# A change to a kernel

A Trainium2 kernel in Tile. Each change is traced through the code before it is run; then its result is given, and at the end why.

## The inputs

From the reference program:

~~~python
D_MODEL = 2048
BATCH = 1
SEQ = 256
DEPTH = 2
GRID_W = 64
POOL_WINDOWS = (2, 4, 8, 16)
POOL_GROUPS = 4
POOL_GROUP_W = D_MODEL // 16
POOL_W = POOL_GROUPS * POOL_GROUP_W
ATT_HEAD_DIM = 128
ATT_HEADS = (D_MODEL - POOL_W) // ATT_HEAD_DIM
ATT_KV_HEADS = 4
ATT_GROUP = ATT_HEADS // ATT_KV_HEADS
Q_W = ATT_HEADS * ATT_HEAD_DIM
KV_W = ATT_KV_HEADS * ATT_HEAD_DIM
Q_BLOCK = 128
ROPE_THETA = 10000.0
AB_IN_W = POOL_W + Q_W + 2 * KV_W
AB_OUT_W = POOL_W + Q_W
MLSTM_HEADS = 8
MLSTM_HEAD_DIM = D_MODEL // MLSTM_HEADS
MLSTM_W = MLSTM_HEADS * MLSTM_HEAD_DIM
MLSTM_CHUNK = 64
C_IN_W = 4 * MLSTM_W + 4 * MLSTM_HEADS
FORGET_BIAS = 3.0
D_FF = 5632
CONV_WIDTH = 3
NORM_EPS = 1e-6
kernel_name = "hybrid_pool_gqa_mlstm_convffn_encoder"
_drawn_inputs = setup_inputs
def setup_inputs(seed: int = 0) -> dict:
    key = jax.random.key(seed)
    ks = jax.random.split(key, 20)
    n_even = (DEPTH + 1) // 2
    n_odd = DEPTH // 2
    f32 = jnp.float32
    def dense(k, shape, fan_in):
        return jax.random.normal(k, shape, f32) * (fan_in ** -0.5)
    def gain(k, shape):
        return 1.0 + 0.02 * jax.random.normal(k, shape, f32)
    x = jax.random.normal(ks[0], (BATCH, SEQ, D_MODEL), f32)
    norm_mix = gain(ks[1], (DEPTH, D_MODEL))
    norm_ffn = gain(ks[2], (DEPTH, D_MODEL))
    w_in_ab = dense(ks[3], (n_even, D_MODEL, AB_IN_W), D_MODEL)
    pool_w = dense(ks[4], (n_even, POOL_GROUPS, POOL_GROUP_W, POOL_GROUP_W), POOL_GROUP_W)
    pool_scale = gain(ks[5], (n_even, POOL_W))
    q_norm = gain(ks[6], (n_even, ATT_HEAD_DIM))
    k_norm = gain(ks[7], (n_even, ATT_HEAD_DIM))
    w_out_ab = dense(ks[8], (n_even, AB_OUT_W, D_MODEL), AB_OUT_W)
    w_in_c = dense(ks[9], (n_odd, D_MODEL, C_IN_W), D_MODEL)
    gate_base = jnp.array([0.0, FORGET_BIAS, 0.0, FORGET_BIAS], f32)[None, :, None]
    b_gate_c = (gate_base + 0.1 * jax.random.normal(ks[10], (n_odd, 4, MLSTM_HEADS), f32)).reshape(
        n_odd, 4 * MLSTM_HEADS
    )
    h_norm_c = gain(ks[11], (n_odd, MLSTM_W))
    w_out_c = dense(ks[12], (n_odd, MLSTM_W, D_MODEL), MLSTM_W)
    w_up = dense(ks[13], (DEPTH, D_MODEL, 2 * D_FF), D_MODEL)
    conv_w = dense(ks[14], (DEPTH, CONV_WIDTH, 2 * D_FF), CONV_WIDTH)
    conv_b = 0.02 * jax.random.normal(ks[15], (DEPTH, 2 * D_FF), f32)
    w_down = dense(ks[16], (DEPTH, D_FF, D_MODEL), D_FF)
    return {
        "x": x,
        "norm_mix": norm_mix,
        "norm_ffn": norm_ffn,
        "w_in_ab": w_in_ab,
        "pool_w": pool_w,
        "pool_scale": pool_scale,
        "q_norm": q_norm,
        "k_norm": k_norm,
        "w_out_ab": w_out_ab,
        "w_in_c": w_in_c,
        "b_gate_c": b_gate_c,
        "h_norm_c": h_norm_c,
        "w_out_c": w_out_c,
        "w_up": w_up,
        "conv_w": conv_w,
        "conv_b": conv_b,
        "w_down": w_down,
    }
def setup_inputs(seed=0):
    import zlib
    import numpy as np
    out = dict(_drawn_inputs(seed))
    spreads = {}
    factors = {'pool_scale': 4.151,
     'q_norm': 8.0,
     'k_norm': 8.0,
     'h_norm_c': 23.05,
     'norm_ffn': 3.138,
     'conv_b': 3.208}
    for name, (base, spread) in spreads.items():
        noise = np.random.default_rng([zlib.crc32(name.encode()), seed]).standard_normal(out[name].shape)
        drawn = base * np.exp(spread * noise) if base else spread * noise
        out[name] = jnp.asarray(drawn.astype(out[name].dtype))
    for name, factor in factors.items():
        out[name] = (out[name] * factor).astype(out[name].dtype)
    return out
~~~

## The kernel

This version passes the check below. Parts that the changes do not touch are left out, as marked.

~~~python
from contextlib import ExitStack
import numpy as np
import concourse.bass as bass
import concourse.tile as tile
from concourse import mybir
from concourse._compat import with_exitstack
F32 = mybir.dt.float32
F32R = mybir.dt.float32r
AF = mybir.ActivationFunctionType
ALU = mybir.AluOpType
AX = mybir.AxisListType
PSUM = bass.MemoryType.PSUM
P = 128
D = 2048
S = 256
KT = D // P
GRID_W = 64
THETA = 10000.0
EPS = 1e-6
HD = 128
HEADS = 12
KVH = 4
GROUP = HEADS // KVH
WINDOWS = (2, 4, 8, 16)
MH = 8
MD = 256
DFF = 5632
FT = DFF // P
FCH = [8, 8, 8, 8, 8, 4]
CH = 8
NEG = -1.0e30
ATT_PARTS = [[4 + h for h in range(8)], [0, 1, 2, 3], [4 + h for h in range(8, 12)]]
ML_PARTS = [list(range(12)), list(range(12, 16))]
C_GAIN = 0
C_ID = 64
C_ONE = C_ID + P
C_CONV = C_ONE + P
C_PSC = C_CONV + 2 * 88 * 4
C_HN = C_PSC + 4
NC_ALL = C_HN + 16
A_QN = 0
A_COS = A_QN + 512
A_PW = A_COS + 512
A_INV = A_PW + 512
NC_ATT = A_INV + 1024
M_MSK = 0
M_BG = M_MSK + 512
NC_ML = M_BG + 32
class Stream:
    def __init__(self, nc, wpool, spool, srcs, load_ahead, split_ahead):
        self.nc, self.wpool, self.spool, self.srcs = nc, wpool, spool, srcs
        self.la, self.sa = load_ahead, split_ahead
        self.w, self.hl = {}, {}
        self.n_load = self.n_split = self.at = 0
    def _load(self):
        i = self.n_load
        w = self.wpool.tile([P, CH * P], F32, tag="w", name=f"w{i}")
        self.nc.sync.dma_start(w, self.srcs[i])
        self.w[i] = w
        self.n_load += 1
    def _split(self):
        i = self.n_split
        w = self.w.pop(i)
        hl = self.spool.tile([P, 2, CH * P], F32R, tag="hl", name=f"hl{i}")
        self.nc.scalar.copy(hl[:, 0, :], w)
        self.nc.vector.tensor_sub(hl[:, 1, :], w, hl[:, 0, :].bitcast(F32))
        self.hl[i] = hl
        self.n_split += 1
    def ahead(self, i):
        n = len(self.srcs)
        while self.n_load < min(n, i + self.la + 1):
            if self.n_load >= self.n_split + self.la - self.sa + 1:
                self._split()
            self._load()
        while self.n_split < min(n, i + self.sa + 1):
            self._split()
    def next(self):
        i = self.at
        self.ahead(i)
        self.at += 1
        return self.hl.pop(i)
@with_exitstack
def trunk(ctx: ExitStack, tc: tile.TileContext, xT, call, catt, cml, wgate, weights, out):
    nc = tc.nc
    v, a, g, pe = nc.vector, nc.scalar, nc.gpsimd, nc.tensor
    def pool(name, bufs, **kw):
        return ctx.enter_context(tc.tile_pool(name=name, bufs=bufs, **kw))
    cp = pool("const", 1)
    xp = pool("xres", 1)
    actp = pool("act", 1)
    wp = pool("wraw", 6)
    sp = pool("wsplit", 4)
    smp = pool("small", 2)
    mmp = pool("mm", 2, space=PSUM)
    psp = pool("ps", 4, space=PSUM)
    cst = cp.tile([P, NC_ALL], F32, tag="call", name="cst")
    a.dma_start(cst[:, :C_CONV], call[:, :C_CONV])
    x = xp.tile([P, KT, S], F32, tag="x", name="x")
    st = Stream(nc, wp, sp, weights, 5, 2)
    for i in range(4):
        nc.sync.dma_start(x[:, 4 * i : 4 * i + 4, :], xT[:, 4 * i : 4 * i + 4, :])
        st.n_load < 3 and st._load()
    a.dma_start(cst[:, C_CONV:], call[:, C_CONV:])
    ident = cst[:, C_ID : C_ID + P]
    ones = cst[:, C_ONE : C_ONE + P]
    def gain(n, k):
        c = C_GAIN + n * KT + k
        return cst[:, c : c + 1]
    def mm(out_, lhsT, rhs, start, stop):
        pe.matmul(out_, lhsT, rhs, start=start, stop=stop, skip_group_check=True)
    def rsqrt(ss, n, scale, name):
        t = smp.tile([P, n], F32, tag=f"rv{n}", name=f"rv_{name}")
        v.tensor_scalar(t, ss, scale, EPS, ALU.mult, ALU.add)
        y = smp.tile([P, n], F32, tag=f"ry{n}", name=f"ry_{name}")
        g.tensor_tensor(y, t, mhalf[:, :n], ALU.pow)
        e = smp.tile([P, n], F32, tag=f"re{n}", name=f"re_{name}")
        v.tensor_mul(e, y, y)
        v.tensor_mul(e, e, t)
        v.tensor_scalar(e, e, -0.5, 1.5, ALU.mult, ALU.add)
        v.tensor_mul(e, e, y)
        return e
    mhalf = cp.tile([P, 8], F32, tag="mhalf", name="mhalf")
    v.memset(mhalf, -0.5)
    class Norm:
        def __init__(self, n):
            self.n = n
            self.xx = actp.tile([P, KT, 2, S], F32R, tag="A", name=f"xx{n}")
            self.acc = smp.tile([P, S], F32, tag="acc", name=f"acc{n}")
            self.done = 0
        def add(self, k, cnt):
            n = self.n
            for j in range(k, k + cnt):
                a.activation(self.xx[:, j, 0, :], x[:, j, :], AF.Copy, scale=gain(n, j))
                v.scalar_tensor_tensor(
                    self.xx[:, j, 1, :], x[:, j, :], gain(n, j),
                    self.xx[:, j, 0, :].bitcast(F32), ALU.mult, ALU.subtract)
                if self.done == 0:
                    a.activation(self.acc, x[:, j, :], AF.Square)
                else:
                    sq = smp.tile([P, S], F32, tag="sq", name=f"sq{n}_{j}")
                    a.activation(sq, x[:, j, :], AF.Square)
                    g.tensor_add(self.acc, self.acc, sq)
                self.done += 1
        def finish(self):
            n = self.n
            pt = psp.tile([P, 512], F32, tag="ps", name=f"nps{n}")
            for t in range(2):
                mm(pt[:, t : t + 1], self.acc[:, t * P : t * P + P], ones[:, 0:1], True, True)
            self.rcol = rsqrt(pt[:, 0:2], 2, 1.0 / D, f"n{n}")
            dg = smp.tile([P, 2, P], F32, tag="sq", name=f"dg{n}")
            for t in range(2):
                v.tensor_scalar_mul(dg[:, t, :], ident, self.rcol[:, t : t + 1])
            pr = psp.tile([P, 512], F32, tag="ps", name=f"npr{n}")
            mm(pr[:, 0:S], ones, dg.rearrange("p a b -> p (a b)"), True, True)
            self.R = smp.tile([P, S], F32, tag="R", name=f"R{n}")
            v.tensor_copy(self.R, pr[:, 0:S])
    def stat_group(act, kts, name):
        ps = mmp.tile([P, 2, 2, S], F32, tag="mm", name=name)
        stat_part(ps, act, kts, True, True)
        return ps
    def stat_part(ps, act, kts, first, last):
        n = len(kts)
        hl = None
        for i, k in enumerate(kts):
            if i % 4 == 0:
                hl = st.next()
            src = act(k)
            for m in range(2):
                c = ((i % 4) * 2 + m) * P
                mm(ps[:, m].rearrange("p a b -> p (a b)"), hl[:, 0, c : c + P],
                   src.rearrange("p a b -> p (a b)"), first and i == 0, False)
                mm(ps[:, m, 1, :], hl[:, 1, c : c + P], src[:, 0, :], False, last and i == n - 1)
    def mov_group(act, name):
        ps = mmp.tile([P, 2, 512], F32, tag="mm", name=name)
        hl = None
        for k in range(KT):
            if k % 2 == 0:
                hl = st.next()
            src = act(k)
            c = (k % 2) * 512
            for t in range(2):
                xh, xl = src[:, 0, t * P : t * P + P], src[:, 1, t * P : t * P + P]
                mm(ps[:, t, :], xh, hl[:, 0, c : c + 512], k == 0, False)
                mm(ps[:, t, :], xh, hl[:, 1, c : c + 512], False, False)
                mm(ps[:, t, :], xl, hl[:, 0, c : c + 512], False, k == KT - 1)
        return ps
    def gather(tp, ps, name):
        tb = tp.tile([P, 2, S], F32, tag="tb", name=f"tb_{name}")
        a.copy(tb, ps[:, :, 1, :])
        v.tensor_add(tb, ps[:, :, 0, :], tb)
        return tb
    def bc(ap, n):
        return ap.unsqueeze(1).to_broadcast([ap.shape[0], n, ap.shape[1]])
    def out_proj(cat, norm, tp, name, parts):
        pss = [mmp.tile([P, 2, 2, S], F32, tag="mm", name=f"op{name}_{i}") for i in range(2)]
        for i, kts in enumerate(parts):
            for ps in pss:
                stat_part(ps, cat, kts, i == 0, i == len(parts) - 1)
        for d2 in range(KT // 2):
            ps = pss[d2] if d2 < 2 else stat_group(cat, sum(parts, []), f"op{name}_{d2}")
            u = gather(tp, ps, f"op{name}_{d2}")
            xs = x[:, 2 * d2 : 2 * d2 + 2, :]
            g.tensor_add(xs, xs, u)
            norm.add(2 * d2, 2)
    def attention_layer(norm, nxt):
        with ExitStack() as es:
            def lp(name, bufs):
                return es.enter_context(tc.tile_pool(name=name, bufs=bufs, reuse_waits="tile"))
            kp, tp, t1p = lp("att_c", 1), lp("att_t", 2), lp("att_1", 1)
            kc = tp.tile([P, A_PW], F32, tag="rot", name="katt")
            a.dma_start(kc, catt[:, :A_PW])
            catb = [actp.tile([P, 8, 2, S], F32R, tag=f"B{i}", name=f"cat{i}") for i in range(2)]
            def cat(k):
                return catb[k // 8][:, k % 8]
            tab = kp.tile([P, 4, 2, P], F32, tag="tab", name="tab")
            for i in range(4):
                gn = kc[:, A_QN + i * P : A_QN + (i + 1) * P]
                tr = kc[:, A_COS + (i % 2) * 2 * P : A_COS + (i % 2 + 1) * 2 * P]
                g.tensor_mul(tab[:, i], tr.rearrange("p (t d) -> p t d", t=2), bc(gn, 2))
            def block(ps, ti, dst, name):
                rot = tp.tile([P, 2, 512], F32, tag="rot", name=f"rot_{name}")
                for t in range(2):
                    q0 = tp.tile([P, 512], F32, tag="q0", name=f"q0_{name}{t}")
                    a.activation(q0, ps[:, t, :], AF.Copy, scale=norm.rcol[:, t : t + 1])
                    sq = t1p.tile([P, 512], F32, tag="qsq", name=f"qsq_{name}{t}")
                    g.tensor_mul(sq, q0, q0)
                    ss = smp.tile([P, 4], F32, tag="qss", name=f"qss_{name}{t}")
                    v.tensor_reduce(ss, sq.rearrange("p (h d) -> p h d", h=4), AX.X, ALU.add)
                    rq = rsqrt(ss, 4, 1.0 / HD, f"q{name}{t}")
                    t2 = t1p.tile([P, 512], F32, tag="qt2", name=f"qt2_{name}{t}")
                    q4 = q0.rearrange("p (h a b c) -> p h a b c", h=4, a=2, b=2)
                    o4 = t2.rearrange("p (h a b c) -> p h a b c", h=4, a=2, b=2)
                    gs = tab[:, ti + 1, t].rearrange("p (a b c) -> p a b c", a=2, b=2)
                    for b in range(2):
                        gb = gs[:, :, b, :].unsqueeze(1).to_broadcast([P, 4, 2, 32])
                        v.tensor_mul(o4[:, :, :, b, :], q4[:, :, :, 1 - b, :], gb)
                    r = rot[:, t, :]
                    g.tensor_mul(r.rearrange("p (h d) -> p h d", h=4),
                                 q0.rearrange("p (h d) -> p h d", h=4), bc(tab[:, ti, t], 4))
                    g.tensor_add(r, r, t2)
                    r4 = r.rearrange("p (h d) -> p h d", h=4)
                    v.tensor_mul(r4, r4, rq.unsqueeze(2).to_broadcast([P, 4, P]))
                for h2 in range(2):
                    tr = psp.tile([P, 2, S], F32, tag="ps", name=f"tr_{name}{h2}")
                    for h in range(2):
                        for t in range(2):
                            c = (2 * h2 + h) * P
                            pe.transpose(tr[:, h, t * P : t * P + P], rot[:, t, c : c + P], ident)
                    d = dst(h2)
                    a.copy(d[:, 0], tr)
                    v.tensor_sub(d[:, 1], tr, d[:, 0].bitcast(F32))
            def head(h, qt, hh, kt, vt):
                kv = h // GROUP
                sc = psp.tile([P, 2, S], F32, tag="ps", name=f"sc{h}")
                for t in range(2):
                    q_h = qt[:, 0, hh, t * P : t * P + P]
                    q_l = qt[:, 1, hh, t * P : t * P + P]
                    mm(sc[:, t, :], q_h, kt[:, 0, kv, :], t == 0, False)
                    mm(sc[:, t, :], q_h, kt[:, 1, kv, :], False, False)
                    mm(sc[:, t, :], q_l, kt[:, 0, kv, :], False, t == 1)
                scale = HD ** -0.5
                mx = smp.tile([P, 2], F32, tag="mx", name=f"mx{h}")
                v.tensor_reduce(mx, sc, AX.X, ALU.max)
                v.tensor_scalar_mul(mx, mx, -scale)
                pr = tp.tile([P, 2, S], F32, tag="pr", name=f"pr{h}")
                sm = smp.tile([P, 2], F32, tag="sm", name=f"sm{h}")
                for t in range(2):
                    a.activation(pr[:, t, :], sc[:, t, :], AF.Exp, bias=mx[:, t : t + 1], scale=scale,
                                 accum_out=sm[:, t : t + 1])
                v.reciprocal(sm, sm)
                for t in range(2):
                    v.tensor_scalar_mul(pr[:, t, :], pr[:, t, :], sm[:, t : t + 1])
                tr = psp.tile([P, 2, S], F32, tag="ps", name=f"ptr{h}")
                for s_ in range(2):
                    for t in range(2):
                        pe.transpose(tr[:, s_, t * P : t * P + P], pr[:, t, s_ * P : s_ * P + P], ident)
                pt = tp.tile([P, 2, 2, S], F32R, tag="pt", name=f"pt{h}")
                a.copy(pt[:, 0], tr)
                v.tensor_sub(pt[:, 1], tr, pt[:, 0].bitcast(F32))
                ov = psp.tile([P, 2, S], F32, tag="ps", name=f"ov{h}")
                for s_ in range(2):
                    v_h = vt[:, 0, s_, kv * P : kv * P + P]
                    v_l = vt[:, 1, s_, kv * P : kv * P + P]
                    mm(ov[:, 0, :], v_h, pt[:, 0, s_, :], s_ == 0, False)
                    mm(ov[:, 0, :], v_h, pt[:, 1, s_, :], False, False)
                    mm(ov[:, 0, :], v_l, pt[:, 0, s_, :], False, s_ == 1)
                c = cat(4 + h)
                a.copy(c[:, 0, :], ov[:, 0, :])
                v.tensor_sub(c[:, 1, :], ov[:, 0, :], c[:, 0, :].bitcast(F32))
            def xx(k):
                return norm.xx[:, k]
            ps = mov_group(xx, "kproj")
            norm.finish()
            kt = kp.tile([P, 2, 4, S], F32R, tag="kt", name="kt")
            block(ps, 2, lambda h2: kt[:, :, 2 * h2 : 2 * h2 + 2, :], "k")
            vt = kp.tile([P, 2, 2, 512], F32R, tag="vt", name="vt")
            for qb in range(3):
                ps = mov_group(xx, f"qproj{qb}")
                qt = [tp.tile([P, 2, 2, S], F32R, tag="qt", name=f"qt{qb}{i}") for i in range(2)]
                block(ps, 0, lambda h2: qt[h2], f"q{qb}")
                if qb == 0:
                    ps = mov_group(xx, "vproj")
                    vf = tp.tile([P, 2, 512], F32, tag="rot", name="vf")
                    for t in range(2):
                        a.activation(vf[:, t, :], ps[:, t, :], AF.Copy, scale=norm.rcol[:, t : t + 1])
                    a.copy(vt[:, 0], vf)
                    v.tensor_sub(vt[:, 1], vf, vt[:, 0].bitcast(F32))
                for hh in range(4):
                    head(qb * 4 + hh, qt[hh // 2], hh % 2, kt, vt)
            pw = tp.tile([P, 4, P], F32, tag="rot", name="pw")
            a.dma_start(pw.rearrange("p g d -> p (g d)"), catt[:, A_PW : A_PW + 512])
            inv = tp.tile([P, 4, S], F32, tag="rot", name="inv")
            a.dma_start(inv.rearrange("p g d -> p (g d)"), catt[:, A_INV:])
            for g2 in range(2):
                ps = stat_group(xx, list(range(KT)), f"pool{g2}")
                u = gather(tp, ps, f"pool{g2}")
                v.tensor_mul(u, u, bc(norm.R, 2))
                py = psp.tile([P, 2, S], F32, tag="ps", name=f"py{g2}")
                for j in range(2):
                    gi = 2 * g2 + j
                    w = WINDOWS[gi]
                    pad = tp.tile([P, S + 16], F32, tag="q0", name=f"pad{gi}")
                    v.memset(pad, 0.0)
                    v.tensor_copy(pad[:, 8 : 8 + S], u[:, j, :])
                    n, ln = 1, S + 16
                    cur = pad
                    while n < w:
                        nx = t1p.tile([P, S + 16], F32, tag=("qsq", "qt2")[n.bit_length() % 2], name=f"w{gi}_{n}")
                        ln -= n
                        v.tensor_add(nx[:, :ln], cur[:, :ln], cur[:, n : n + ln])
                        cur, n = nx, 2 * n
                    o = 8 - w // 2
                    ms = tp.tile([P, S], F32, tag="pr", name=f"ms{gi}")
                    v.tensor_mul(ms, cur[:, o : o + S], inv[:, gi])
                    v.tensor_sub(ms, ms, u[:, j, :])
                    mm(py[:, j, :], pw[:, gi, :], ms, True, True)
                    ys = tp.tile([P, S], F32, tag="pr", name=f"ys{gi}")
                    a.activation(ys, py[:, j, :], AF.Copy, scale=cst[:, C_PSC + gi : C_PSC + gi + 1])
                    c = cat(gi)
                    a.copy(c[:, 0, :], ys)
                    v.tensor_sub(c[:, 1, :], ys, c[:, 0, :].bitcast(F32))
            out_proj(cat, nxt, tp, "0", ATT_PARTS)
    def mlstm_layer(norm, nxt):
        with ExitStack() as es:
            def lp(name, bufs):
                return es.enter_context(tc.tile_pool(name=name, bufs=bufs, reuse_waits="tile"))
            kp, tp, t1p = lp("ml_c", 1), lp("ml_t", 2), lp("ml_1", 1)
            kc = kp.tile([P, NC_ML], F32, tag="kc", name="kml")
            a.dma_start(kc, cml)
            wgf = t1p.tile([P, KT, 32], F32, tag="vf", name="wgf")
            a.dma_start(wgf, wgate)
            wg = t1p.tile([P, KT, 2, 32], F32R, tag="at", name="wg")
            a.copy(wg[:, :, 0, :], wgf)
            v.tensor_sub(wg[:, :, 1, :], wgf, wg[:, :, 0, :].bitcast(F32))
            identr = kp.tile([P, P], F32R, tag="identr", name="identr")
            a.copy(identr, ident)
            catb = [actp.tile([P, 8, 2, S], F32R, tag=f"B{i}", name=f"mcat{i}") for i in range(2)]
            def cat(k):
                return catb[k // 8][:, k % 8]
            def xx(k):
                return norm.xx[:, k]
            def gates():
                ps = psp.tile([P, 2, 2, 32], F32, tag="ps", name="gps")
# ... lines 364 to 371 left out
                gb = kp.tile([P, 2, 32], F32, tag="gb", name="gb")
                a.copy(gb, ps[:, :, 1, :])
                v.tensor_add(gb, ps[:, :, 0, :], gb)
                gp = kp.tile([P, 2, 2, 40], F32, tag="gp", name="gp")
# ... lines 376 to 384 left out
                rows = psp.tile([P, 2, S], F32, tag="ps", name="rows")
# ... lines 386 to 390 left out
                Q = slice(0, 40)
                ra = t1p.tile([40, 4, S], F32, tag="vf", name="rows_a")
                rb = t1p.tile([40, 4, S], F32, tag="at", name="rows_b")
# ... lines 394 to 409 left out
                gr = kp.tile([40, 2, S], F32R, tag="gr", name="gr")
                a.copy(gr[:, 0], gg)
                v.tensor_sub(gr[:, 1], gg, gr[:, 0].bitcast(F32))
                cols = psp.tile([P, 2, 2, 40], F32, tag="ps", name="cols")
# ... lines 414 to 418 left out
                mc = kp.tile([P, 2, 8, 2, 2], F32, tag="mc", name="mc")
# ... lines 420 to 424 left out
            def scaled(ps, name, scale, hl):
                u = gather(tp, ps, name)
                v.scalar_tensor_tensor(u, u, scale, bc(norm.R, 2), ALU.mult, ALU.mult)
                if not hl:
                    return u
                r = tp.tile([P, 2, 2, S], F32R, tag=name[0] + "hl", name=f"hl_{name}")
                a.copy(r[:, 0], u)
                v.tensor_sub(r[:, 1], u, r[:, 0].bitcast(F32))
                return r
# ... lines 434 to 439 left out
            def scores(h, q, kk, gr, mc):
                G = psp.tile([P, 2, S], F32, tag="ps", name=f"G{h}")
# ... lines 442 to 446 left out
                arg = t1p.tile([P, 6 * P], F32, tag="arg", name=f"arg{h}")
# ... lines 448 to 451 left out
                qk = psp.tile([P, 2, S], F32, tag="ps", name=f"qk{h}")
# ... lines 453 to 458 left out
                den = smp.tile([P, 4], F32, tag="den", name=f"den{h}")
# ... lines 460 to 462 left out
                r = smp.tile([P, 4], F32, tag="denr", name=f"denr{h}")
# ... lines 464 to 466 left out
                A = t1p.tile([P, 2, S], F32, tag="Amat", name=f"A{h}")
# ... lines 468 to 472 left out
                tr = psp.tile([P, 2, S], F32, tag="ps", name=f"atr{h}")
# ... lines 474 to 476 left out
                at = t1p.tile([P, 2, 2, S], F32R, tag="at", name=f"at{h}")
# ... lines 478 to 480 left out
            def values(h, at, vt, hh):
                av = psp.tile([P, 2, MD], F32, tag="ps", name=f"av{h}")
# ... lines 483 to 489 left out
                ss = smp.tile([P, 2], F32, tag="hss", name=f"hss{h}")
                hn = t1p.tile([P, 2, MD], F32, tag="hn", name=f"hn{h}")
# ... lines 492 to 497 left out
            def gated(h, hn, og):
                tr = psp.tile([P, 2, S], F32, tag="ps", name=f"htr{h}")
                for e in range(2):
                    for t in range(2):
                        pe.transpose(tr[:, e, t * P : t * P + P], hn[:, t, e * P : e * P + P], ident)
                y = t1p.tile([P, 2, S], F32, tag="y", name=f"y{h}")
                for e in range(2):
                    c = C_HN + 2 * h + e
                    v.scalar_tensor_tensor(y[:, e, :], tr[:, e, :], cst[:, c : c + 1], og[:, e, :],
                                           ALU.mult, ALU.mult)
                dst = catb[h // 4][:, (2 * h) % 8 : (2 * h) % 8 + 2]
                a.copy(dst[:, :, 0, :], y)
                v.tensor_sub(dst[:, :, 1, :], y, dst[:, :, 0, :].bitcast(F32))
            gr = mc = None
            for hp in range(MH // 2):
                ps = mov_group(xx, f"mv{hp}")
                if hp == 0:
                    norm.finish()
                vf = t1p.tile([P, 2, 512], F32, tag="vf", name=f"mvf{hp}")
                for t in range(2):
                    a.activation(vf[:, t, :], ps[:, t, :], AF.Copy, scale=norm.rcol[:, t : t + 1])
                vt = t1p.tile([P, 2, 2, 512], F32R, tag="vt", name=f"mvt{hp}")
                a.copy(vt[:, 0], vf)
                v.tensor_sub(vt[:, 1], vf, vt[:, 0].bitcast(F32))
                if hp == 0:
                    gr, mc = gates()
                for hh in range(2):
                    h = 2 * hp + hh
                    q = scaled(stat_group(xx, list(range(KT)), f"mq{h}"), f"q{h}", MD ** -0.5, True)
                    kk = scaled(stat_group(xx, list(range(KT)), f"mk{h}"), f"k{h}", 1.0, True)
                    at = scores(h, q, kk, gr, mc)
                    hn = values(h, at, vt, hh)
                    o = scaled(stat_group(xx, list(range(KT)), f"mo{h}"), f"o{h}", 1.0, False)
                    og = t1p.tile([P, 2, S], F32, tag="og", name=f"og{h}")
                    a.activation(og, o, AF.Exp, scale=-1.0)
                    g.tensor_scalar_add(og, og, 1.0)
                    v.reciprocal(og, og)
                    gated(h, hn, og)
            out_proj(cat, nxt, tp, "1", ML_PARTS)
    def ffn_layer(layer, norm, nxt):
        with ExitStack() as es:
            def lp(name, bufs):
                return es.enter_context(tc.tile_pool(name=name, bufs=bufs, reuse_waits="tile"))
            tp = lp(f"ff{layer}", 2)
            def cw(tl, j):
                c = C_CONV + layer * 88 * 4 + tl * 4 + j
                return cst[:, c : c + 1]
            def xx(k):
                return norm.xx[:, k]
            def up(f, gt, i):
                ps = stat_group(xx, list(range(KT)), f"up{layer}_{f}")
                if f == 0:
                    norm.finish()
                u = gather(tp, ps, f"up{layer}_{f}")
                g.tensor_mul(u, u, bc(norm.R, 2))
                y = tp.tile([P, 2, S], F32, tag="y", name=f"y{layer}_{f}")
                for j in range(2):
                    tl = f + j * FT
                    a.activation(y[:, j, :], u[:, j, :], AF.Identity, scale=cw(tl, 1), bias=cw(tl, 3))
                    v.scalar_tensor_tensor(y[:, j, 1:S], u[:, j, 0 : S - 1], cw(tl, 0), y[:, j, 1:S],
                                           ALU.mult, ALU.add)
                    v.scalar_tensor_tensor(y[:, j, 0 : S - 1], u[:, j, 1:S], cw(tl, 2), y[:, j, 0 : S - 1],
                                           ALU.mult, ALU.add)
                s_ = tp.tile([P, S], F32, tag="silu", name=f"s{layer}_{f}")
                a.activation(s_, y[:, 0, :], AF.Silu)
                v.tensor_mul(s_, s_, y[:, 1, :])
                a.copy(gt[:, i, 0, :], s_)
                v.tensor_sub(gt[:, i, 1, :], s_, gt[:, i, 0, :].bitcast(F32))
            def down_evac(u, d0, last):
                xs = x[:, d0 : d0 + 2, :]
                if last and nxt is None:
                    v.tensor_add(xs, xs, u)
                    nc.sync.dma_start(out[:, d0 : d0 + 2, :], xs)
                    return
                g.tensor_add(xs, xs, u)
                if last:
                    nxt.add(d0, 2)
            def down(c, gt, last):
                for d2 in range(KT // 2):
                    ps = stat_group(lambda k: gt[:, k], list(range(FCH[c])), f"dn{layer}_{c}_{d2}")
                    down_evac(gather(tp, ps, f"dn{layer}_{c}_{d2}"), 2 * d2, last)
            f, gts = 0, []
            for c, n in enumerate(FCH):
                gt = actp.tile([P, 8, 2, S], F32R, tag=f"B{c % 2}", name=f"g{layer}_{c}")
                gts.append(gt)
                for i in range(n):
                    up(f, gt, i)
                    f += 1
                if c:
                    down(c - 1, gts[c - 1], False)
            down(len(FCH) - 1, gts[-1], True)
# ... lines 589 to 597 left out
def _stat(w, kts):
    k = len(kts)
    t = w.reshape(k, P, 2, P)[:, :, :, :]
    return t.reshape(k // 4, 4, P, 2, P).transpose(0, 2, 1, 3, 4).reshape(k // 4, P, CH * P)
def _mov(w):
    return w.reshape(KT // 2, 2, P, 512).transpose(0, 2, 1, 3).reshape(KT // 2, P, CH * P)
def _out_chunks(w, parts):
    t = w.reshape(KT, P, D)
    def some(kts, c):
        return _stat(t[kts][:, :, c : c + 256].reshape(len(kts) * P, 256), kts)
    out = [some(kts, c) for kts in parts for c in (0, 256)]
    return np.concatenate(out + [some(sum(parts, []), c) for c in range(512, D, 256)])
def _att_chunks(w_in, w_out):
    pool_w, q_w = 512, HEADS * HD
    cols = [pool_w + q_w, pool_w, pool_w + q_w + 512, pool_w + 512, pool_w + 1024]
    a = [_mov(w_in[:, c : c + 512]) for c in cols]
    a += [_stat(w_in[:, c : c + 256], range(KT)) for c in (0, 256)]
    return np.concatenate(a), _out_chunks(w_out, ATT_PARTS)
def _ml_chunks(w_in, w_out):
    a = []
    for hp in range(MH // 2):
        a.append(_mov(w_in[:, 2 * D + hp * 512 : 2 * D + hp * 512 + 512]))
        for h in (2 * hp, 2 * hp + 1):
            for part in (0, 1, 3):
                c = part * D + h * MD
                a.append(_stat(w_in[:, c : c + 256], range(KT)))
    return np.concatenate(a), _out_chunks(w_out, ML_PARTS)
def _up_chunks(w):
    t = w.reshape(KT // 4, 4, P, 2, FT, P)
    return np.ascontiguousarray(t.transpose(4, 0, 2, 1, 3, 5)).reshape(FT * (KT // 4), P, CH * P)
def _down_chunks(w):
    out, k0 = [], 0
    for n in FCH:
        rows = w[k0 * P : (k0 + n) * P]
        out += [_stat(rows[:, c : c + 256], range(n)) for c in range(0, D, 256)]
        k0 += n
    return np.concatenate(out)
def _ffn_order():
    seq, u, d = [], 0, 0
    for c, n in enumerate(FCH):
        seq += [("u", u + i) for i in range(4 * n)]
        u += 4 * n
        if c:
            m = FCH[c - 1] // 4 * 8
            seq += [("d", d + i) for i in range(m)]
            d += m
    m = FCH[-1] // 4 * 8
    seq += [("d", d + i) for i in range(m)]
    return seq
def _constants():
    rows = S // GRID_W
    row = np.repeat(np.arange(rows), GRID_W).astype(np.float32)
    col = np.tile(np.arange(GRID_W), rows).astype(np.float32)
    half = HD // 2
    inv = (1.0 / (np.float32(THETA) ** (np.arange(0, half, 2, dtype=np.float32) / np.float32(half)))).astype(np.float32)
# ... lines 653 to 655 left out
    sign = np.tile(np.repeat(np.array([-1.0, 1.0], np.float32), 32), 2)
# ... lines 657 to 668 left out
def kernel(**inputs):
# ... lines 670 to 674 left out
    def per_part(vec):
        return vec.reshape(-1, P).T
# ... lines 677 to 680 left out
        parts = [per_part(i["conv_w"][l, j]) for j in range(3)] + [per_part(i["conv_b"][l])]
        conv.append(np.stack(parts, axis=2).reshape(P, 88 * 4))
# ... lines 683 to 686 left out
    def rolled(vec):
        return vec.reshape(2, 2, 32)[:, ::-1].reshape(HD)
    def rep(vec):
        return np.broadcast_to(vec.reshape(1, -1), (P, vec.size))
    qn, kn = i["q_norm"][0], i["k_norm"][0]
    catt = np.concatenate(
        [rep(qn), rep(rolled(qn)), rep(kn), rep(rolled(kn)), cs,
         i["pool_w"][0].transpose(1, 0, 2).reshape(P, 512), invc], axis=1)
# ... lines 695 to 709 left out
    t = {k: nc.dram_tensor(f"in_{k}", val.shape, F32, kind="ExternalInput").ap() for k, val in arrays.items()}
    o = nc.dram_tensor("out", (P, KT, S), F32, kind="ExternalOutput").ap()
    def chunks(name):
        return [t[name][j] for j in range(arrays[name].shape[0])]
    def ffn(l):
        u, d = chunks(f"up{l}"), chunks(f"dn{l}")
        return [(u if w == "u" else d)[j] for w, j in _ffn_order()]
    weights = chunks("a_in") + chunks("a_out") + ffn(0) + chunks("m_in") + chunks("m_out") + ffn(1)
    with tile.TileContext(nc, schedule_with_timeline_sim=True) as tc:
        trunk(tc, t["xT"], t["call"], t["catt"], t["cml"], t["wgate"], weights, o)
    r = _run(nc, [{f"in_{k}": val for k, val in arrays.items()}], core_ids=[0])
    y = r.results[0]["out"]
    return np.ascontiguousarray(y.transpose(1, 0, 2).reshape(D, S).T).reshape(1, S, D)
~~~

## The check

Each version is built for the chip and then run in the instruction-level simulator with its race detector on. The run must end, and the outputs must be finite and agree with the reference within bounds. A version can fail by a data race, a semaphore race, a deadlock, NaN or inf, wrong values, a read of memory that it has not written, or a refusal by the build. The simulator fills memory that was never written with NaN and refuses most reads of bytes that still belong to an earlier tile. Tile gives a tile its slot at its first write; tiles of one tag take their slots in the order in which the code first writes them, while other ready work may be reordered; a deadlock over slots is found when the kernel is built.

## Change 1, to the kernel above

~~~diff
--- before.py
+++ after.py
@@ -79,6 +79,29 @@
         self.ahead(i)
         self.at += 1
         return self.hl.pop(i)
+class Weave:
+    def __init__(self):
+        self.t, self.q = 0.0, []
+    def add(self, gen, delay=0.0):
+        e = [self.t + delay, gen]
+        self.q.append(e)
+        return e
+    def _run(self, e):
+        try:
+            e[0] = self.t + next(e[1])
+        except StopIteration:
+            self.q.remove(e)
+    def tick(self, dt):
+        self.t += dt
+        for e in self.q:
+            if e[0] <= self.t:
+                self._run(e)
+                break
+    def until(self, done):
+        while self.q and not done():
+            e = min(self.q, key=lambda e: e[0])
+            self.t = max(self.t, e[0])
+            self._run(e)
 @with_exitstack
 def trunk(ctx: ExitStack, tc: tile.TileContext, xT, call, catt, cml, wgate, weights, out):
     nc = tc.nc
@@ -91,6 +114,7 @@
     wp = pool("wraw", 6)
     sp = pool("wsplit", 4)
     smp = pool("small", 2)
+    sm1 = pool("small1", 1)
     mmp = pool("mm", 2, space=PSUM)
     psp = pool("ps", 4, space=PSUM)
     cst = cp.tile([P, NC_ALL], F32, tag="call", name="cst")
@@ -101,6 +125,7 @@
         nc.sync.dma_start(x[:, 4 * i : 4 * i + 4, :], xT[:, 4 * i : 4 * i + 4, :])
         st.n_load < 3 and st._load()
     a.dma_start(cst[:, C_CONV:], call[:, C_CONV:])
+    wv = Weave()
     ident = cst[:, C_ID : C_ID + P]
     ones = cst[:, C_ONE : C_ONE + P]
     def gain(n, k):
@@ -125,7 +150,7 @@
         def __init__(self, n):
             self.n = n
             self.xx = actp.tile([P, KT, 2, S], F32R, tag="A", name=f"xx{n}")
-            self.acc = smp.tile([P, S], F32, tag="acc", name=f"acc{n}")
+            self.acc = sm1.tile([P, S], F32, tag="acc", name=f"acc{n}")
             self.done = 0
         def add(self, k, cnt):
             n = self.n
@@ -147,13 +172,18 @@
             for t in range(2):
                 mm(pt[:, t : t + 1], self.acc[:, t * P : t * P + P], ones[:, 0:1], True, True)
             self.rcol = rsqrt(pt[:, 0:2], 2, 1.0 / D, f"n{n}")
+            yield 2.5
             dg = smp.tile([P, 2, P], F32, tag="sq", name=f"dg{n}")
             for t in range(2):
                 v.tensor_scalar_mul(dg[:, t, :], ident, self.rcol[:, t : t + 1])
+            yield 1.0
             pr = psp.tile([P, 512], F32, tag="ps", name=f"npr{n}")
             mm(pr[:, 0:S], ones, dg.rearrange("p a b -> p (a b)"), True, True)
-            self.R = smp.tile([P, S], F32, tag="R", name=f"R{n}")
+            self.R = sm1.tile([P, S], F32, tag="R", name=f"R{n}")
             v.tensor_copy(self.R, pr[:, 0:S])
+        def finish_now(self):
+            for _ in self.finish():
+                pass
     def stat_group(act, kts, name):
         ps = mmp.tile([P, 2, 2, S], F32, tag="mm", name=name)
         stat_part(ps, act, kts, True, True)
@@ -170,6 +200,7 @@
                 mm(ps[:, m].rearrange("p a b -> p (a b)"), hl[:, 0, c : c + P],
                    src.rearrange("p a b -> p (a b)"), first and i == 0, False)
                 mm(ps[:, m, 1, :], hl[:, 1, c : c + P], src[:, 0, :], False, last and i == n - 1)
+            wv.tick(0.645)
     def mov_group(act, name):
         ps = mmp.tile([P, 2, 512], F32, tag="mm", name=name)
         hl = None
@@ -183,6 +214,7 @@
                 mm(ps[:, t, :], xh, hl[:, 0, c : c + 512], k == 0, False)
                 mm(ps[:, t, :], xh, hl[:, 1, c : c + 512], False, False)
                 mm(ps[:, t, :], xl, hl[:, 0, c : c + 512], False, k == KT - 1)
+            wv.tick(1.29)
         return ps
     def gather(tp, ps, name):
         tb = tp.tile([P, 2, S], F32, tag="tb", name=f"tb_{name}")
@@ -191,9 +223,10 @@
         return tb
     def bc(ap, n):
         return ap.unsqueeze(1).to_broadcast([ap.shape[0], n, ap.shape[1]])
-    def out_proj(cat, norm, tp, name, parts):
+    def out_proj(cat, norm, tp, name, parts, ready):
         pss = [mmp.tile([P, 2, 2, S], F32, tag="mm", name=f"op{name}_{i}") for i in range(2)]
         for i, kts in enumerate(parts):
+            ready(i)
             for ps in pss:
                 stat_part(ps, cat, kts, i == 0, i == len(parts) - 1)
         for d2 in range(KT // 2):
@@ -219,27 +252,35 @@
                 g.tensor_mul(tab[:, i], tr.rearrange("p (t d) -> p t d", t=2), bc(gn, 2))
             def block(ps, ti, dst, name):
                 rot = tp.tile([P, 2, 512], F32, tag="rot", name=f"rot_{name}")
+                ss = smp.tile([P, 8], F32, tag="qss", name=f"qss_{name}")
+                sqs = []
                 for t in range(2):
                     q0 = tp.tile([P, 512], F32, tag="q0", name=f"q0_{name}{t}")
                     a.activation(q0, ps[:, t, :], AF.Copy, scale=norm.rcol[:, t : t + 1])
-                    sq = t1p.tile([P, 512], F32, tag="qsq", name=f"qsq_{name}{t}")
-                    g.tensor_mul(sq, q0, q0)
-                    ss = smp.tile([P, 4], F32, tag="qss", name=f"qss_{name}{t}")
-                    v.tensor_reduce(ss, sq.rearrange("p (h d) -> p h d", h=4), AX.X, ALU.add)
-                    rq = rsqrt(ss, 4, 1.0 / HD, f"q{name}{t}")
-                    t2 = t1p.tile([P, 512], F32, tag="qt2", name=f"qt2_{name}{t}")
+                    for h in range(4):
+                        sq = t1p.tile([P, S + 16], F32, tag="w", name=f"qsq_{name}{t}{h}")
+                        a.activation(sq[:, :P], ps[:, t, h * P : h * P + P], AF.Square,
+                                     scale=norm.rcol[:, t : t + 1], accum_out=ss[:, 4 * t + h : 4 * t + h + 1])
+                    r = rot[:, t, :]
+                    g.tensor_mul(r.rearrange("p (h d) -> p h d", h=4),
+                                 q0.rearrange("p (h d) -> p h d", h=4), bc(tab[:, ti, t], 4))
                     q4 = q0.rearrange("p (h a b c) -> p h a b c", h=4, a=2, b=2)
+                    t2 = t1p.tile([P, 512], F32, tag=f"qt2{t}", name=f"qt2_{name}{t}")
                     o4 = t2.rearrange("p (h a b c) -> p h a b c", h=4, a=2, b=2)
                     gs = tab[:, ti + 1, t].rearrange("p (a b c) -> p a b c", a=2, b=2)
                     for b in range(2):
                         gb = gs[:, :, b, :].unsqueeze(1).to_broadcast([P, 4, 2, 32])
                         v.tensor_mul(o4[:, :, :, b, :], q4[:, :, :, 1 - b, :], gb)
-                    r = rot[:, t, :]
-                    g.tensor_mul(r.rearrange("p (h d) -> p h d", h=4),
-                                 q0.rearrange("p (h d) -> p h d", h=4), bc(tab[:, ti, t], 4))
-                    g.tensor_add(r, r, t2)
-                    r4 = r.rearrange("p (h d) -> p h d", h=4)
-                    v.tensor_mul(r4, r4, rq.unsqueeze(2).to_broadcast([P, 4, P]))
+                    sqs.append(t2)
+                yield 2.5
+                rq = rsqrt(ss, 8, 1.0 / HD, f"q{name}")
+                for t in range(2):
+                    g.tensor_add(rot[:, t, :], rot[:, t, :], sqs[t])
+                yield 5.0
+                for t in range(2):
+                    r4 = rot[:, t, :].rearrange("p (h d) -> p h d", h=4)
+                    v.tensor_mul(r4, r4, rq[:, 4 * t : 4 * t + 4].unsqueeze(2).to_broadcast([P, 4, P]))
+                yield 2.5
                 for h2 in range(2):
                     tr = psp.tile([P, 2, S], F32, tag="ps", name=f"tr_{name}{h2}")
                     for h in range(2):
@@ -249,6 +290,7 @@
                     d = dst(h2)
                     a.copy(d[:, 0], tr)
                     v.tensor_sub(d[:, 1], tr, d[:, 0].bitcast(F32))
+                    yield 1.0
             def head(h, qt, hh, kt, vt):
                 kv = h // GROUP
                 sc = psp.tile([P, 2, S], F32, tag="ps", name=f"sc{h}")
@@ -269,7 +311,8 @@
                                  accum_out=sm[:, t : t + 1])
                 v.reciprocal(sm, sm)
                 for t in range(2):
-                    v.tensor_scalar_mul(pr[:, t, :], pr[:, t, :], sm[:, t : t + 1])
+                    a.activation(pr[:, t, :], pr[:, t, :], AF.Copy, scale=sm[:, t : t + 1])
+                yield 5.0
                 tr = psp.tile([P, 2, S], F32, tag="ps", name=f"ptr{h}")
                 for s_ in range(2):
                     for t in range(2):
@@ -277,6 +320,9 @@
                 pt = tp.tile([P, 2, 2, S], F32R, tag="pt", name=f"pt{h}")
                 a.copy(pt[:, 0], tr)
                 v.tensor_sub(pt[:, 1], tr, pt[:, 0].bitcast(F32))
+                yield 3.5
+                while "v" not in done:
+                    yield 1.0
                 ov = psp.tile([P, 2, S], F32, tag="ps", name=f"ov{h}")
                 for s_ in range(2):
                     v_h = vt[:, 0, s_, kv * P : kv * P + P]
@@ -287,59 +333,84 @@
                 c = cat(4 + h)
                 a.copy(c[:, 0, :], ov[:, 0, :])
                 v.tensor_sub(c[:, 1, :], ov[:, 0, :], c[:, 0, :].bitcast(F32))
+                done.add(h)
             def xx(k):
                 return norm.xx[:, k]
-            ps = mov_group(xx, "kproj")
-            norm.finish()
+            done = set()
             kt = kp.tile([P, 2, 4, S], F32R, tag="kt", name="kt")
-            block(ps, 2, lambda h2: kt[:, :, 2 * h2 : 2 * h2 + 2, :], "k")
             vt = kp.tile([P, 2, 2, 512], F32R, tag="vt", name="vt")
-            for qb in range(3):
-                ps = mov_group(xx, f"qproj{qb}")
+            def k_block(ps):
+                fin = norm.finish()
+                yield next(fin)
+                yield from block(ps, 2, lambda h2: kt[:, :, 2 * h2 : 2 * h2 + 2, :], "k")
+                yield from fin
+            def q_block(ps, qb, gap):
                 qt = [tp.tile([P, 2, 2, S], F32R, tag="qt", name=f"qt{qb}{i}") for i in range(2)]
-                block(ps, 0, lambda h2: qt[h2], f"q{qb}")
-                if qb == 0:
-                    ps = mov_group(xx, "vproj")
-                    vf = tp.tile([P, 2, 512], F32, tag="rot", name="vf")
-                    for t in range(2):
-                        a.activation(vf[:, t, :], ps[:, t, :], AF.Copy, scale=norm.rcol[:, t : t + 1])
-                    a.copy(vt[:, 0], vf)
-                    v.tensor_sub(vt[:, 1], vf, vt[:, 0].bitcast(F32))
+                yield from block(ps, 0, lambda h2: qt[h2], f"q{qb}")
                 for hh in range(4):
-                    head(qb * 4 + hh, qt[hh // 2], hh % 2, kt, vt)
-            pw = tp.tile([P, 4, P], F32, tag="rot", name="pw")
-            a.dma_start(pw.rearrange("p g d -> p (g d)"), catt[:, A_PW : A_PW + 512])
-            inv = tp.tile([P, 4, S], F32, tag="rot", name="inv")
-            a.dma_start(inv.rearrange("p g d -> p (g d)"), catt[:, A_INV:])
-            for g2 in range(2):
-                ps = stat_group(xx, list(range(KT)), f"pool{g2}")
+                    wv.add(head(qb * 4 + hh, qt[hh // 2], hh % 2, kt, vt), gap * hh)
+            def pool_group(ps, g2):
+                if g2 == 0:
+                    pw = tp.tile([P, 4, P], F32, tag="rot", name="pw")
+                    a.dma_start(pw.rearrange("p g d -> p (g d)"), catt[:, A_PW : A_PW + 512])
+                    inv = tp.tile([P, 4, S], F32, tag="rot", name="inv")
+                    a.dma_start(inv.rearrange("p g d -> p (g d)"), catt[:, A_INV:])
+                    pool_c.extend((pw, inv))
+                pw, inv = pool_c
                 u = gather(tp, ps, f"pool{g2}")
                 v.tensor_mul(u, u, bc(norm.R, 2))
+                yield 0.6
+                mss = []
+                for j in range(2):
+                    gi = 2 * g2 + j
+                    w = WINDOWS[gi]
+                    eng = (v, g)[gi == 2]
+                    pad = tp.tile([P, S + 16], F32, tag="q0", name=f"pad{gi}")
+                    g.memset(pad, 0.0)
+                    g.tensor_copy(pad[:, 8 : 8 + S], u[:, j, :])
+                    n, ln = 1, S + 16
+                    cur = pad
+                    while n < w:
+                        nx = t1p.tile([P, S + 16], F32, tag=("w", f"qt2{j}")[n.bit_length() % 2],
+                                      name=f"w{gi}_{n}")
+                        ln -= n
+                        eng.tensor_add(nx[:, :ln], cur[:, :ln], cur[:, n : n + ln])
+                        cur, n = nx, 2 * n
+                    o = 8 - w // 2
+                    ms = tp.tile([P, S], F32, tag="pr", name=f"ms{gi}")
+                    eng.tensor_mul(ms, cur[:, o : o + S], inv[:, gi])
+                    eng.tensor_sub(ms, ms, u[:, j, :])
+                    mss.append(ms)
+                    yield 1.0
+                yield 3.0
                 py = psp.tile([P, 2, S], F32, tag="ps", name=f"py{g2}")
                 for j in range(2):
                     gi = 2 * g2 + j
-                    w = WINDOWS[gi]
-                    pad = tp.tile([P, S + 16], F32, tag="q0", name=f"pad{gi}")
-                    v.memset(pad, 0.0)
-                    v.tensor_copy(pad[:, 8 : 8 + S], u[:, j, :])
-                    n, ln = 1, S + 16
-                    cur = pad
-                    while n < w:
-                        nx = t1p.tile([P, S + 16], F32, tag=("qsq", "qt2")[n.bit_length() % 2], name=f"w{gi}_{n}")
-                        ln -= n
-                        v.tensor_add(nx[:, :ln], cur[:, :ln], cur[:, n : n + ln])
-                        cur, n = nx, 2 * n
-                    o = 8 - w // 2
-                    ms = tp.tile([P, S], F32, tag="pr", name=f"ms{gi}")
-                    v.tensor_mul(ms, cur[:, o : o + S], inv[:, gi])
-                    v.tensor_sub(ms, ms, u[:, j, :])
-                    mm(py[:, j, :], pw[:, gi, :], ms, True, True)
+                    mm(py[:, j, :], pw[:, gi, :], mss[j], True, True)
                     ys = tp.tile([P, S], F32, tag="pr", name=f"ys{gi}")
                     a.activation(ys, py[:, j, :], AF.Copy, scale=cst[:, C_PSC + gi : C_PSC + gi + 1])
                     c = cat(gi)
                     a.copy(c[:, 0, :], ys)
                     v.tensor_sub(c[:, 1, :], ys, c[:, 0, :].bitcast(F32))
-            out_proj(cat, nxt, tp, "0", ATT_PARTS)
+                done.add(f"pool{g2}")
+            wv.add(k_block(mov_group(xx, "kproj")), 1.0)
+            wv.add(q_block(mov_group(xx, "qproj0"), 0, 5.5))
+            ps = mov_group(xx, "vproj")
+            vf = tp.tile([P, 2, 512], F32, tag="rot", name="vf")
+            for t in range(2):
+                a.activation(vf[:, t, :], ps[:, t, :], AF.Copy, scale=norm.rcol[:, t : t + 1])
+            a.copy(vt[:, 0], vf)
+            v.tensor_sub(vt[:, 1], vf, vt[:, 0].bitcast(F32))
+            done.add("v")
+            for qb in (1, 2):
+                wv.add(q_block(mov_group(xx, f"qproj{qb}"), qb, (5.5, 4.5)[qb - 1]))
+            pool_c = []
+            for g2 in range(2):
+                wv.add(pool_group(stat_group(xx, list(range(KT)), f"pool{g2}"), g2))
+            need = [set(range(8)), {"pool0", "pool1"}, set(range(8, 12))]
+            def ready(i):
+                wv.until(lambda: need[i] <= done)
+            out_proj(cat, nxt, tp, "0", ATT_PARTS, ready)
     def mlstm_layer(norm, nxt):
         with ExitStack() as es:
             def lp(name, bufs):
@@ -512,7 +583,7 @@
             for hp in range(MH // 2):
                 ps = mov_group(xx, f"mv{hp}")
                 if hp == 0:
-                    norm.finish()
+                    norm.finish_now()
                 vf = t1p.tile([P, 2, 512], F32, tag="vf", name=f"mvf{hp}")
                 for t in range(2):
                     a.activation(vf[:, t, :], ps[:, t, :], AF.Copy, scale=norm.rcol[:, t : t + 1])
@@ -533,7 +604,7 @@
                     g.tensor_scalar_add(og, og, 1.0)
                     v.reciprocal(og, og)
                     gated(h, hn, og)
-            out_proj(cat, nxt, tp, "1", ML_PARTS)
+            out_proj(cat, nxt, tp, "1", ML_PARTS, lambda i: None)
     def ffn_layer(layer, norm, nxt):
         with ExitStack() as es:
             def lp(name, bufs):
@@ -547,7 +618,7 @@
             def up(f, gt, i):
                 ps = stat_group(xx, list(range(KT)), f"up{layer}_{f}")
                 if f == 0:
-                    norm.finish()
+                    norm.finish_now()
                 u = gather(tp, ps, f"up{layer}_{f}")
                 g.tensor_mul(u, u, bc(norm.R, 2))
                 y = tp.tile([P, 2, S], F32, tag="y", name=f"y{layer}_{f}")
@@ -715,7 +786,7 @@
         u, d = chunks(f"up{l}"), chunks(f"dn{l}")
         return [(u if w == "u" else d)[j] for w, j in _ffn_order()]
     weights = chunks("a_in") + chunks("a_out") + ffn(0) + chunks("m_in") + chunks("m_out") + ffn(1)
-    with tile.TileContext(nc, schedule_with_timeline_sim=True) as tc:
+    with tile.TileContext(nc) as tc:
         trunk(tc, t["xT"], t["call"], t["catt"], t["cml"], t["wgate"], weights, o)
     r = _run(nc, [{f"in_{k}": val for k, val in arrays.items()}], core_ids=[0])
     y = r.results[0]["out"]
~~~

### Trace

1. Hunks in order.
- `Weave`: a Python queue of generators; no device memory.
- `sm1` (bufs 1): takes `acc` and `R` out of `smp`.
- `Norm.finish`: becomes a generator with two yields; `finish_now` drains it.
- `stat_part`: `wv.tick(0.645)` per k. `mov_group`: `wv.tick(1.29)` per k.
- `out_proj`: calls `ready(i)` before each part.
- `block`: `ss` [P,8], Square with `accum_out`, tags `w`, `qt20`, `qt21` in `t1p`, four kinds of yield.
- `head`: normalises on ACT, yields, waits on "v", records in `done`.
- Attention body: `k_block`, `q_block`, `pool_group`, `need`. Pool windows are partly on GpSimd.
- mLSTM and FFN: `finish_now` and a no-op `ready`. `TileContext(nc)` loses the timeline option.

2. Python mechanics. `e[0] = self.t + next(e[1])` could re-enter a running generator if one called `tick`. None does: every `mov_group(...)` and `stat_group(...)` is an argument evaluated in the main flow. `tick` breaks after one run, so removal during iteration is harmless. Weight chunks are consumed in the order k, q0, v, q1, q2, pool0, pool1, the order of `cols`.

3. Clock for k. `kproj` makes 16 ticks on an empty queue, t=20.64, and `k_block` is due at 21.64. In `qproj0` it runs at 21.93 (`rcol`), 24.51 (Copy, squares), 27.09 (rsqrt), 32.25, 34.83 and 36.12 (both halves of `kt`), 37.41 (`dg`), 38.70 (`R`). So `norm.rcol`, `kt` and `norm.R` all exist before `q_block` at 42.57. `vf` reads `rcol` later still.

4. Clock for q0 and v. `q_block` 0 runs at 42.57, 45.15, 50.31, 52.89, 54.18, and ends at 55.47, adding heads 0 to 3. Head 0 scores at 56.76 and transposes at 61.92. Could `ov0` be traced before `vt` is written? `while "v" not in done` guards it, and its third part comes at 65.79, after `done.add("v")`. Closed.

5. `qt` has two slots. Head 3 makes its score reads at 74.82; q1 writes `qt` from 95.46. For q2, heads 6 and 7 read `qt11` at 109.65 and 115.455; `tr_q20` writes `qt20` at 116.1, and `qt21` follows at 117.39. Each old reader is traced before the new write.

6. `mm` has two slots of two banks, `ps` has four of one: eight banks. `pool1` reuses `qproj2`'s slot; the last reads of `qproj2` are traced at 105.135, during pool0, before pool1's first matmul. `op0_0` reuses pool0's slot (gather at 114.165). `op0_1` reuses pool1's; in `ready(0)` the earliest entry is pool1 at 123.84, so its gather is traced before head 7 ends the loop. No cycle.

7. `rot` has two slots: kc, rot_k, rot_q0, vf, rot_q1, rot_q2, pw, inv. At 114.165 the DMA of `inv` is traced, needing the slot of `rot_q2`, whose transposes come at 116.1 and 117.39. Is this a cycle? It is a write placed before the release it needs. `tr_q21` needs rot_q2, a `ps` slot (that of `ov5`) and `qt21`; none depends on `inv`. `ms0` needs `inv`, but no `pr` tile feeding `tr_q2` comes after it. Ready work may be scheduled past the blocked DMA, so the chain resolves.

8. `pr` has two slots, in order pr6, pr7, ms0, ms1, pr8, ys0, ys1, pr9, ms2, ms3, pr10, ys2, ys3, pr11. ms1 (118.035) waits for pr7's reader `ptr7` (120.615), whose inputs are free of ms1. pr8 (121.26) waits for ms0's reader `py0` (123.195). ys1 waits for `ptr8` (126.695). Does `ps` close this into a ring? Its order is ptr7, sc8, py0, sc9, ov7, ptr8. py0 is held by ys1, and sc9 by pr9, which is behind ys1. ov7 takes ptr7's slot, and ptr8 takes sc8's, freed once pr8 is computed. Thus ptr8 runs, ys1 runs, pr9 runs.

9. Second round: sc10, ptr9, ov8, py1, ov9, ptr10, sc11. ms3 waits for ptr9. sc10 waits on pr10, which waits on ms2 read by py1. ys3 waits for ptr10; pr10 feeds ptr10. Every wait ends on work that does not need the waiter.

10. Done sets: heads 0 to 7 complete at `ready(0)`; pool1 completes at 131.21, inside part 0, before `ready(1)`; head 10 ends at 137.66, head 11 in `ready(2)`. Part 0 reads k=4..11, part 1 reads 0..3, part 2 reads 12..15, each written before in the trace.

11. Values in `block`: Square of `ps*rcol` equals q0 squared; eight `accum_out` columns fill `ss`, and `mhalf` is 8 wide. `rq[:, 4*t : 4*t+4]` matches the layout. `rot` is q0*tab plus t2, then times rq, as before. `w` squares are never read; the next write only follows the last.

12. Pool windows: n=1 uses qt2j, n=2 w, n=4 qt2j, n=8 w; each overwritten tile was last read one step earlier. `g.memset` and `g.tensor_copy` touch SBUF only, so no PSUM operand reaches GpSimd. The Trainium skill says GpSimd cores own fixed partitions, and these operations stay within theirs. py's two matmuls are single-shot in separate columns; per the Trainium skill's PSUM page a start clears bits, not data.

13. `acc` and `R` with one slot: each successor's first write is traced after the last read of the old one (`R0` ends with pool1, `R1` starts in the FFN). Space: t1p grows by about 1.1 KiB while single `acc` and `R` free 2 KiB.

14. Left-out lines in gates, scores and values are untouched. The riskiest access is the `inv` write into rot_q2's slot, together with the `pr`/`ps` interplay; it is closed by `tr_q21` needing nothing from `inv`, and `ptr8` nothing from ys1 or pr9. The residual risk is a slot deadlock in the build. The forecast is a pass.

Verdict before the run: it passes the check (chance of passing: 77 in 100).

### Result

The version passed the check.

## Why change 1 passed

A near version deadlocked:

~~~text
DeadlockException: Deadlock detected!
Tile rot_q2_1296 (needed by I-1308, InstTensorTensor from kernel.py::265) is waiting for a slot of tag 'rot' of pool 'att_t' (bufs=2); all of that tag's slots are held by inv_1249, pw_1247.
Tile pad0_1516 (needed by I-1517, InstMemset from kernel.py::362) is waiting for a slot of tag 'q0' of pool 'att_t' (bufs=2); all of that tag's slots are held by q0_q20_1298, q0_q21_1312.
Tile hl54_1871 (needed by I-1872, InstTensorCopy from kernel.py::65) is waiting for a slot of tag 'hl' of pool 'wsplit' (bufs=4); all of that tag's slots are held by hl49_1610, hl51_1729, hl52_1775, hl53_1816.
[cut]
~~~

From that version to this one:

~~~diff
--- before.py
+++ after.py
@@ -351,4 +351,11 @@
                     wv.add(head(qb * 4 + hh, qt[hh // 2], hh % 2, kt, vt), gap * hh)
             def pool_group(ps, g2):
+                if g2 == 0:
+                    pw = tp.tile([P, 4, P], F32, tag="rot", name="pw")
+                    a.dma_start(pw.rearrange("p g d -> p (g d)"), catt[:, A_PW : A_PW + 512])
+                    inv = tp.tile([P, 4, S], F32, tag="rot", name="inv")
+                    a.dma_start(inv.rearrange("p g d -> p (g d)"), catt[:, A_INV:])
+                    pool_c.extend((pw, inv))
+                pw, inv = pool_c
                 u = gather(tp, ps, f"pool{g2}")
                 v.tensor_mul(u, u, bc(norm.R, 2))
@@ -398,8 +405,5 @@
             for qb in (1, 2):
                 wv.add(q_block(mov_group(xx, f"qproj{qb}"), qb, (5.5, 4.5)[qb - 1]))
-            pw = tp.tile([P, 4, P], F32, tag="rot", name="pw")
-            a.dma_start(pw.rearrange("p g d -> p (g d)"), catt[:, A_PW : A_PW + 512])
-            inv = tp.tile([P, 4, S], F32, tag="rot", name="inv")
-            a.dma_start(inv.rearrange("p g d -> p (g d)"), catt[:, A_INV:])
+            pool_c = []
             for g2 in range(2):
                 wv.add(pool_group(stat_group(xx, list(range(KT)), f"pool{g2}"), g2))
~~~

Tag `rot` has two slots, given in the order of first writes (the stated Tile rule, which the message's held-slot list bears out). The danger is where `pw` and `inv` fall relative to `rot_q2`. In the near version their DMAs stood after `for qb in (1, 2)`, at t=103.20. `q_block` 2 was queued but had not run; its first part comes at 105.135, inside pool0's matmuls. So `pw` and `inv` took both slots first.

The message shows the ring: `rot_q2` waits for slots "held by inv_1249, pw_1247"; `pad0` waits for `q0` slots held by `q0_q20` and `q0_q21`. Those are released only after `g.tensor_mul(r...` writes `rot_q2` from them. `inv` is released only after `eng.tensor_mul(ms, ...)`, which needs `pad0`. The waiting `hl54` is likely a consequence.

Here `if g2 == 0:` puts both allocations at the start of `pool_group`, queued at 113.52 and run at 114.165. The order becomes `rot_q1`, `rot_q2`, `pw`, `inv`. `inv` waits for the transposes of `rot_q2`, traced at 116.1 and 117.39, and these need neither `inv` nor `pad0`. The build found no cycle.

On a chip. No chip run of this version is shown, and a pass in the simulator leaves that open.

The trace in hindsight. The forecast was right, and step 7 decided it: it gave the `rot` order ending `rot_q2`, `pw`, `inv` and showed that `tr_q21` does not depend on `inv`. One clause is false: step 2 calls every `mov_group(...)` and `stat_group(...)` an argument, but `ps = mov_group(xx, "vproj")` is a plain assignment. It also runs in the main flow, so no generator calls `tick` and the conclusion of the step stands. The recount confirms 105.135 for `q_block` 2, 114.165 for the gather, 116.1 and 117.39 for the transposes, 126.695 for `ptr8`, 131.21 for pool1, and 1088 bytes of growth in `t1p` against 2048 freed. The result settles the slot-deadlock doubt left in step 14 and the `pr`/`ps` chains of steps 8 and 9. Step 14 named the left-out lines without resting on them. Step 7 did not ask what the opposite order of `inv` and `rot_q2` would do; that is the near version's failure.

To carry over. When work is deferred into generators that share a pool tag, list the first writes in the order in which the generators run, and check that no long-lived tile takes its slot ahead of a queued tile whose progress its own readers need.
